# A change to a kernel

A Trainium2 kernel in Tile. Each change is traced through the code before it is run; then its result is given, and at the end why.

## The inputs

From the reference program:

~~~python
D_MODEL = 2048
BATCH = 1
SEQ = 1024
DEPTH = 1
D_MIX = D_MODEL
D_GMLP = D_MIX // 2
D_LRU = D_MIX - D_GMLP
CHUNK = 128
GMLP_HEAD_DIM = 128
N_GMLP_HEADS = D_GMLP // GMLP_HEAD_DIM
LRU_BLOCK = 128
N_LRU_BLOCKS = D_LRU // LRU_BLOCK
CONV_WIDTH = 4
LRU_C = 8.0
D_PLE = 256
EPS = 1e-6
D_IN_PROJ = 3 * D_GMLP + 2 * D_LRU
kernel_name = "hymba_gmlp_rglru_sandwich_ple"
_first_inputs = setup_inputs
_narrow_inputs = setup_inputs
~~~

The reference program's inputs, by name, type and shape:

~~~text
x: float32 [1, 1024, 2048]
p: float32 [1, 1, 1024, 256]
pre_g: float32 [1, 2048]
w_in: float32 [1, 2048, 5120]
gmlp_ln_g: float32 [1, 1024]
gmlp_ln_b: float32 [1, 1024]
gmlp_ws: float32 [1, 8, 128, 128]
gmlp_bs: float32 [1, 8, 128]
conv_w: float32 [1, 4, 1, 1024]
conv_b: float32 [1, 1024]
w_a: float32 [1, 8, 128, 128]
b_a: float32 [1, 8, 128]
w_x: float32 [1, 8, 128, 128]
b_x: float32 [1, 8, 128]
lam: float32 [1, 1024]
gmlp_out_g: float32 [1, 1024]
lru_out_g: float32 [1, 1024]
w_out: float32 [1, 2048, 2048]
post_g: float32 [1, 2048]
w_pe: float32 [1, 256, 2048]
w_pg: float32 [1, 2048, 2048]
~~~

## The kernel

This version passes the check below. Parts that the changes do not touch are left out, as marked.

~~~python
from contextlib import ExitStack
import concourse.bass as bass
import concourse.tile as tile
from concourse import mybir
from concourse.masks import make_identity
from concourse._compat import with_exitstack
F32 = mybir.dt.float32
F32R = mybir.dt.float32r
AF = mybir.ActivationFunctionType
ALU = mybir.AluOpType
P = 128
T = 1024
D = 2048
TH = 512
NH = 8
NC = 4
EPS = 1e-6
N_RAW = 5
N_HL = 3
N_ACT = 32
N_LD = 4
N_H = 8
_COLS = [("pre_g", 16), ("ln_g", 8), ("ln_b", 8), ("conv_w", 32), ("conv_b", 8), ("b_a", 8),
         ("b_x", 8), ("lam", 8), ("gmlp_out_g", 8), ("lru_out_g", 8), ("post_g", 16)]
_OFF = {}
# ... lines 26 to 29 left out
NCOL = _n
TWOS = (2, 2, 2, 2)
ONES = (1,) * 8
SET2 = (2, 1, 1, 1, 1, 2)
SET2_END = (2, 1, 1, 1, 1, 1, 1)
PAIRS = ((2, 2), (2, 2))
W_AHEAD = 2
A_AHEAD = 3
@with_exitstack
def block_kernel(ctx: ExitStack, tc: tile.TileContext, xq, pT, w_v, w_l1, w_l2, w_u1, w_u2, w_o1, w_o2, w_g1,
                 w_g2, w_e, wsT, w_ax, cols, bs, outq):
    nc = tc.nc
    cpool = ctx.enter_context(tc.tile_pool(name="const", bufs=1))
    pool = ctx.enter_context(tc.tile_pool(name="work", bufs=1))
    zp = ctx.enter_context(tc.tile_pool(name="zp", bufs=8, space=bass.MemoryType.PSUM))
    dpool = ctx.enter_context(tc.tile_pool(name="spill", bufs=1, space=bass.MemoryType.DRAM))
    HALF = [slice(0, TH), slice(TH, T)]
    load, store = nc.sync, nc.scalar
    def dram(name, *shape):
        return dpool.tile(list(shape), F32, name=name)
    def quarters(name):
        return [[dram(f"{name}{q}_{c}", P, 2, TH) for c in range(NC)] for q in range(4)]
    xn_d, y_d, yn_d, o_d, h_d = (quarters(n) for n in ("xn", "y", "yn", "o", "h"))
    m_d = [[dram(f"m{h}_{j}", P, TH) for j in range(2)] for h in range(NH)]
    pe_d = [dram(f"pe{u}", P, 4, TH) for u in range(NH)]
    def parts(name, n, names):
        return [{k: dram(f"{name}{u}_{k}", P, TH) for k in names} for u in range(n)]
    cv = cpool.tile([P, NCOL], F32, name="cv")
    ones_r = cpool.tile([P, P], F32R, name="ones_r")
    ones = ones_r.bitcast(F32)
    ident = cpool.tile([P, P], F32, name="ident")
    def col(name, i):
        o = _OFF[name] + i
        return cv[:, o:o + 1]
    def t_raw():
        return pool.tile([P, T], F32, tag="raw", bufs=N_RAW, name="w_raw")
    def t_act(name, dtype=F32, shape=(P, 2, TH)):
        return pool.tile(list(shape), dtype, tag="act", bufs=N_ACT, name=name)
    def t_ld(name, shape=(P, 2, TH), dtype=F32):
        return pool.tile(list(shape), dtype, tag="ld", bufs=N_LD, name=name)
    def t_h(name):
        return pool.tile([P, TH], F32, tag="h", bufs=N_H, name=name)
    def psum(name="z"):
        return zp.tile([P, TH], F32, tag="z", name=name)
    def sub(out, a, b, engine=None):
        (engine or nc.vector).tensor_tensor(out=out, in0=a, in1=b, op=ALU.subtract)
    def add(out, a, b, engine=None):
        (engine or nc.vector).tensor_tensor(out=out, in0=a, in1=b, op=ALU.add)
    def mul(out, a, b, engine=None):
        (engine or nc.vector).tensor_tensor(out=out, in0=a, in1=b, op=ALU.mult)
    def copy(out, src):
        nc.scalar.activation(out=out, in_=src, func=AF.Copy)
    def split(hi, lo, src):
        copy(hi, src)
        sub(lo, src, hi.bitcast(F32))
    def rsqrt_small(dst, src, n):
        s = cpool.tile([P, n], F32, tag=f"rs_s{n}", bufs=2, name="rs_s")
# ... lines 87 to 92 left out
    def rms_small(accs, n, dst):
        m = dst.shape[1]
        ps = psum("g")
# ... lines 96 to 99 left out
        v = cpool.tile([P, m], F32, tag=f"rms_v{m}", bufs=2, name="rms_v")
# ... lines 101 to 103 left out
    def spread(src, dst):
        hi = cpool.tile([P, 4], F32R, tag="sp_hi", bufs=2, name="sp_hi")
        lo = cpool.tile([P, 4], F32R, tag="sp_lo", bufs=2, name="sp_lo")
        split(hi, lo, src)
        dgs = []
        for r in (hi, lo):
            dgs.append(pool.tile([P, 4, P], F32R, tag="h", bufs=N_H, name="diag"))
# ... lines 111 to 113 left out
        ps = psum("g")
# ... lines 115 to 118 left out
    def add_sq(acc, src, first, tmp=None):
        if first:
            nc.scalar.activation(out=acc, in_=src, func=AF.Square)
        else:
            tmp = t_h("sq") if tmp is None else tmp
            nc.scalar.activation(out=tmp, in_=src, func=AF.Square)
            add(acc, acc, tmp, nc.gpsimd)
    smalls = {}
    def norm(accs, n, s, j, wait):
        yield wait
        small = cpool.tile([P, 4], F32, tag="small", bufs=4, name="small")
        smalls[j] = small
        rms_small(accs, n, small)
        yield 1
        dst = pool.tile([P, TH], F32, tag="s", bufs=4, name="s")
        yield from spread(small, dst)
        s[j] = dst
    marks, steps, tasks, early = [], [], [], {}
    def load_late(out, src):
        ins = load.dma_start(out=out, in_=src)
        if marks:
            tc.add_manual_dep(ins.ins, marks[-1].ins.name,
                              mybir.DependencyInfo(mybir.DependencyClass.Sync, mybir.DependencyReason.DATA),
                              reason="load_late")
    def spawn(task):
        wait(task, [0, task])
# ... lines 145 to 162 left out
        def __init__(self, prep, mm, post=None, acts=()):
            self.prep, self.mm, self.post, self.acts = prep, mm, post, list(acts)
            self.hl = None
            steps.append(self)
    def issue():
# ... lines 168 to 184 left out
        while tasks:
            tick()
    def weights(src, start=False):
        raw = t_raw()
        if start:
            for c in HALF:
                load.dma_start(out=raw[:, c], in_=src[:, c])
        else:
            load.dma_start(out=raw, in_=src)
        return raw
    def heads(raw, start=False):
        hl = pool.tile([P, 2, T], F32R, tag="hl", bufs=N_HL, name="w_hl")
        for c in HALF if start else (slice(0, T),):
            split(hl[:, 0, c], hl[:, 1, c], raw[:, c])
        return hl
    class Acts:
        def __init__(self, name, fetch, t2_d=None, t1_d=None, made_t=False, wide=None):
            self.fetch, self.made, self.made_t, self.wide = fetch, {}, made_t, wide or t_ld
            self.t2_d = t2_d or [dram(f"{name}t2_{c}", P, 2, TH) for c in range(NC)]
            self.t1_d = t1_d
        def put(self, v, c, src):
            a = t_act("a" + v + "h", F32R), t_act("a" + v + "l", F32R)
            split(a[0], a[1], src)
            self.made[v, c] = a
        def again(self, d, c):
            t = t_ld("t")
            load_late(t, d[c])
            return t
        def make(self, v, c):
            if (v, c) in self.made:
                return
            if v in ("11", "21"):
                self.put(v, c, self.fetch({"11": 0, "21": 2}[v], c))
            elif v in ("T1", "T2"):
                if self.made_t:
                    self.put(v, c, self.again(self.t2_d if v == "T2" else self.t1_d, c))
                    return
                x11, x12 = self.fetch(0, c), self.fetch(1, c, self.wide)
                sub(x11, x12, x11)
                x22 = self.fetch(3, c, self.wide)
                t2 = t_ld("t2")
                sub(t2, x22, x11)
                store.dma_start(out=self.t2_d[c], in_=t2)
                self.put("T2", c, t2)
                if self.t1_d is not None:
                    store.dma_start(out=self.t1_d[c], in_=x11)
                self.put("T1", c, x11)
            elif v in ("T3", "22"):
                x12, x22 = self.fetch(1, c), self.fetch(3, c)
                sub(x12, x22, x12)
                self.put("T3", c, x12)
                self.put("22", c, x22)
            else:
                x21, t2 = self.fetch(2, c), self.again(self.t2_d, c)
                sub(x21, x21, t2)
                self.put("T4", c, x21)
        def calls(self, v, cs):
            return [lambda v=v, c=c: self.make(v, c) for c in cs]
    class Group:
        def __init__(self, w, n, acts):
            self.w, self.n, self.acts = w, n, acts
            self.raws = {}
        def raw(self, q, j):
            return weights(self.w[j, q])
        def step(self, get, v, j, prep, fresh=True, post=None):
            m = 8 // self.n
            def mm(hl):
                pss = get()
                for i in range(m):
                    kp = j * m + i
                    a = [x[:, kp % 2] for x in self.acts.made[v, kp // 2]]
                    for n, (w, x) in enumerate(((0, 0), (1, 0), (0, 1))):
                        for u, ps in enumerate(pss):
                            o = (i * self.n + u) * P
                            ins = nc.tensor.matmul(ps, lhsT=hl[:, w, o:o + P], rhs=a[x],
                                                   start=fresh and kp == 0 and n == 0,
                                                   stop=kp == 7 and n == 2, skip_group_check=True)
                            if (i, n, u) == (0, 0, 0):
                                marks.append(ins)
            return Step(prep, mm, (lambda: [f() for f in post]) if post else None,
                        self.acts.calls(v, range(j * m // 2, (j * m + m + 1) // 2)))
        def bank(self):
            pss = []
            def get():
                if not pss:
                    pss.extend(psum() for _ in range(self.n))
                return pss
            return get
        def each(self, f, get, last):
            return [lambda u=u: f(u, get()[u]) for u in range(self.n)] if last else []
        def set1a(self, p2):
            tiles, end = range(self.n), self.n - 1
            pb = self.bank()
            for j in tiles:
                self.step(pb, "21", j, lambda j=j: heads(self.raw(1, j)), True, self.each(p2, pb, j == end))
        def set1b(self, p1):
            tiles, end = range(self.n), self.n - 1
            self.pa = self.bank()
            for j in tiles:
                self.step(self.pa, "11", j, lambda j=j: heads(self.raw(0, j)), True,
                          self.each(p1, self.pa, j == end))
        def set1c(self, u2, u4):
            tiles, end, s1 = range(self.n), self.n - 1, {}
            def prep_t2(j):
                a21, a22, a11 = self.raw(2, j), self.raw(3, j), self.raw(0, j)
                add(a21, a21, a22)
                sub(a22, a21, a11)
                s1[j] = a21
                return heads(a22)
            for j in tiles:
                self.step(self.pa, "T2", j, lambda j=j: prep_t2(j), False, self.each(u2, self.pa, j == end))
            for j in tiles:
                self.step(self.pa, "T1", j, lambda j=j: heads(s1.pop(j)), False,
                          self.each(u4, self.pa, j == end))
        def set2(self, p7, p74, p3, late=True):
            tiles, r = range(self.n), self.raws
            end = self.n - 1
            pa, pb = self.bank(), self.bank()
            first = len(steps)
            def prep_t3(j):
                a11, a21 = self.raw(0, j), self.raw(2, j)
                sub(a11, a11, a21)
                r["s3", j] = a11
                return heads(a11)
            def prep_22(j):
                a12 = self.raw(1, j)
                if late:
                    r["22", j] = self.raw(3, j)
                a22 = r["22", j] if late else r.pop(("22", j))
                sub(a12, a12, a22, nc.gpsimd)
                add(a12, a12, r.pop(("s3", j)))
                return heads(a12)
# ... lines 317 to 332 left out
            return steps[first:]
    def groups(w, sizes, acts):
        at = 0
        for n in sizes:
            yield at, Group(w[at:at + n], n, acts)
            at += n
    def set1(w, sets, acts, make):
        at = 0
        for sizes in sets:
            first, both = len(steps), []
            for n in sizes:
                both.append((Group(w[at:at + n], n, acts), make(at, n)))
                at += n
            for g, f in both:
                g.set1a(f.p2)
            for g, f in both:
                g.set1b(f.p1)
            for g, f in both:
                g.set1c(f.u2, f.u4)
        return steps[first:]
    def ahead(at, calls):
        for i, f in enumerate(calls):
            early.setdefault(at[i * len(at) // len(calls)], []).append(f)
    class First1:
        def __init__(self, d, at, done):
            self.d, self.at, self.done, self.t = d, at, done, {}
        def p2(self, u, ps):
            self.t[u] = t_h("c11")
            copy(self.t[u], ps)
        def p1(self, u, ps):
            t = self.t[u]
            add(t, t, ps)
            self.done(self.at + u, t)
        def put(self, k, u, ps):
            t = t_h(k)
            copy(t, ps)
            store.dma_start(out=self.d[self.at + u][k], in_=t)
        def u2(self, u, ps):
            self.put("u2", u, ps)
        def u4(self, u, ps):
            self.put("u4", u, ps)
    class Last2:
        def __init__(self, d, at, n, done):
            self.d, self.at, self.n, self.done, self.t = d, at, n, done, {}
        def load(self):
            for u in range(self.n):
                for k in ("u4", "u2"):
                    self.t[u, k] = t_h(k)
                    load_late(self.t[u, k], self.d[self.at + u][k])
        def p7(self, u, ps):
            t = t_h("c22")
            add(t, self.t[u, "u4"], ps)
            self.done(self.at + u, 3, t)
        def p74(self, u, ps):
            t = self.t[u, "u2"]
            add(t, t, ps)
            self.done(self.at + u, 2, t)
# ... lines 390 to 393 left out
        def run(self, group, late=True):
            some = group.set2(self.p7, self.p74, self.p3, late)
            some[0].acts.append(self.load)
            return some
    store.dma_start(out=cv, in_=cols)
    make_identity(nc, ident)
    nc.vector.tensor_scalar(out=ones_r, in0=ident, scalar1=0.0, scalar2=1.0, op0=ALU.mult, op1=ALU.add)
    cs = cpool.tile([P, 8], F32, name="cs")
    ncs = cpool.tile([P, 8], F32, name="ncs")
    def softplus8():
        lam = cv[:, _OFF["lam"]:_OFF["lam"] + 8]
        y, z, z2, q = (cpool.tile([P, 8], F32, name=f"lam_{n}") for n in ("y", "z", "z2", "q"))
# ... lines 406 to 439 left out
    st = cpool.tile([P, 8, 2, 6], F32, name="st")
# ... lines 441 to 450 left out
    def v_pass(j, n):
        pss = []
        def mm(i, c, hl, a):
            if not pss:
                pss.extend(psum() for _ in range(4))
            for e in range(2):
                for m, (x, w) in enumerate(((0, 0), (0, 1), (1, 0))):
                    for b, ps in enumerate(pss):
                        ins = nc.tensor.matmul(ps, lhsT=a[x][:, e, b * P:(b + 1) * P],
                                               rhs=hl[:, w, e * TH:(e + 1) * TH],
                                               start=(i, c, e, m) == (0, 0, 0, 0),
                                               stop=(i, c, e, m) == (1, NC - 1, 1, 2))
                        if (e, m, b) == (0, 0, 0):
                            marks.append(ins)
        def out(b):
            has(rb, j)
            t = t_h("v")
            nc.scalar.activation(out=t, in_=pss[b], func=AF.Gelu_apprx_tanh, scale=smalls[j][:, b:b + 1])
            nc.vector.bn_stats(out=st[:, 4 * j + b, n], in_=t)
            store.dma_start(out=v_d[4 * j + b][:, n], in_=t)
# ... lines 471 to 493 left out
        return steps[-len(order):]
    def fetch_x(q, c, new=t_ld):
        t = new("xn")
        if (q, c) not in xr:
# ... lines 498 to 503 left out
                                           in1=has(rb, q % 2), op0=ALU.mult, op1=ALU.mult)
        store.dma_start(out=xn_d[q][c], in_=t)
        return t
    xt1_d = [dram(f"xt1_{c}", P, 2, TH) for c in range(NC)]
    ax1 = Acts("x", fetch_x, t1_d=xt1_d)
    v_pass(0, 0)
    v_pass(0, 1)
    v_pass(1, 0)
    first = len(steps)
    v_pass(1, 1)
    steps[first].acts.append(softplus8)
    ahead(range(first, first + 8), ax1.calls("21", range(NC)) + ax1.calls("11", range(NC)))
    first = len(steps)
    l_d = parts("l", NH, ("c11", "u2", "u4"))
    u_d = parts("u", NH, ("p7", "p74", "p3"))
    set1(w_l1, PAIRS, ax1, lambda at, n: First1(
        l_d, at, lambda u, t: store.dma_start(out=l_d[u]["c11"], in_=t)))
    def mixing():
# ... lines 522 to 529 left out
        mv = cpool.tile([P, 8, 2], F32, name="mv")
        var = cpool.tile([P, 8], F32, name="var")
        rv = cpool.tile([P, 8], F32, name="rv")
# ... lines 533 to 563 left out
                store.dma_start(out=m_d[h][j], in_=m)
                if h % 2:
                    yield 1
    ax2 = Acts("x", fetch_x, t2_d=ax1.t2_d)
    ahead(range(first, first + 8, 2), ax1.calls("T2", range(NC)))
    first = len(steps) - 8
    ahead([first - 1], [lambda: spawn(mixing())])
    ahead(range(first, first + 8, 2), ax2.calls("T3", range(NC)))
    acc = {}
    def new_acc(name):
        acc[name] = pool.tile([P, T], F32, tag="acc", bufs=1, name=name)
    class Lru:
        def __init__(self, b):
            self.b = b
        def load(self):
            b = self.b
            if b == 0:
                new_acc("b")
            self.xb, self.g = t_act("xb"), t_act("gb")
            load_late(self.xb[:, 0], l_d[b]["c11"])
            load_late(self.xb[:, 1], l_d[b]["u4"])
            load_late(self.g[:, 0], l_d[b]["u2"])
            wg = cpool.tile([P, 2 * P], F32, tag="wg", bufs=1, name="wg")
            load_late(wg, w_ax[b])
            self.wgs = cpool.tile([P, 2, 2 * P], F32R, tag="wgs", bufs=1, name="wgs")
            split(self.wgs[:, 0], self.wgs[:, 1], wg)
        def p7(self, u, ps):
            add(self.g[:, 1], self.xb[:, 1], ps)
        def p74(self, u, ps):
            add(self.g[:, 0], self.g[:, 0], ps)
        def p3(self, u, ps):
# ... lines 595 to 638 left out
    s_b, s_a, s_o = {}, {}, {}
    def put_u(h, k):
        def f(u, ps):
            t = t_h(k)
            copy(t, ps)
            store.dma_start(out=u_d[h][k], in_=t)
        return f
    for at in range(NH + 1):
# ... lines 647 to 649 left out
            some[0].acts.append(l.load)
        if at > 0:
            some = Group(w_u2[at - 1:at], 1, ax2).set2(*(put_u(at - 1, k) for k in ("p7", "p74", "p3")))
    ax3 = Acts("x", fetch_x, t2_d=ax1.t2_d, t1_d=xt1_d, made_t=True)
    ahead(range(len(steps) - 2, len(steps)), ax3.calls("21", range(NC)))
    class LastU:
        def __init__(self, at, n):
            self.at, self.n, self.t, self.squares = at, n, {}, []
        def load(self, j):
            for n in range(self.n):
                h = self.at + n
                for k in ("p3", "p7") if j else ("p74",):
                    self.t[n, k] = t_h(k)
                    load_late(self.t[n, k], u_d[h][k])
                self.t[n, j] = t_h("m")
                load_late(self.t[n, j], m_d[h][j])
        def gated(self, n, j, u, g):
            h, m = self.at + n, self.t.pop((n, j))
            nc.scalar.activation(out=u, in_=u, func=AF.Gelu_apprx_tanh)
            mul(m, m, u)
            nc.scalar.activation(out=u, in_=g, func=AF.Sigmoid)
            mul(g, g, u)
            mul(m, m, g)
            store.dma_start(out=y_d[j][h // 2][:, h % 2], in_=m)
            if (h, j) == (0, 0):
                new_acc("a")
            if self.at + self.n < NH:
                add_sq(acc["a"][:, HALF[j]], m, h == 0, u)
                return
            nc.scalar.activation(out=u, in_=m, func=AF.Square)
            self.squares.append(u)
            if h == NH - 1:
                spawn(norm([acc["a"][:, HALF[j]], *self.squares], D // 2, s_a, j, 1))
                self.squares = []
        def p2(self, n, ps):
            self.t[n] = t_h("u0")
            copy(self.t[n], ps)
        def p1(self, n, ps):
            add(self.t[n], self.t[n], ps)
        def u2(self, n, ps):
            g = self.t.pop((n, "p74"))
            add(g, g, ps)
            self.gated(n, 0, self.t.pop(n), g)
        def u4(self, n, ps):
            u1, g1 = self.t.pop((n, "p3")), self.t.pop((n, "p7"))
            add(g1, g1, ps)
            add(u1, u1, ps)
            self.gated(n, 1, u1, g1)
    lasts = []
    def last_u(at, n):
        lasts.append(LastU(at, n))
        return lasts[-1]
    first = len(steps)
    set1(w_u1, ((2, 2), (2,), (2,)), ax3, last_u)
    for l, n in zip(lasts, (8, 12, 20, 28)):
        for j in range(2):
            steps[first + n + 2 * j].acts.append(lambda l=l, j=j: l.load(j))
    normed = set()
    def fetch_y(q, c, new=t_ld):
        t = new("y")
        if (q, c) in normed:
            load_late(t, yn_d[q][c])
            return t
        normed.add((q, c))
        load_late(t, y_d[q][c])
        i, j = q // 2, q % 2
        s = has(s_b if i else s_a, j)
        for e in range(2):
            nc.vector.scalar_tensor_tensor(out=t[:, e], in0=t[:, e],
                                           scalar=col("lru_out_g" if i else "gmlp_out_g", 2 * c + e),
                                           in1=s, op0=ALU.mult, op1=ALU.mult)
        store.dma_start(out=yn_d[q][c], in_=t)
        return t
    o_u = parts("ou", NH, ("u2", "u4"))
    started = set()
    def done_o(u, q, t, last=None):
        store.dma_start(out=o_d[q][u // 2][:, u % 2], in_=t)
        j = q % 2
        if last is not None:
            sq = t_h("sq")
            nc.scalar.activation(out=sq, in_=t, func=AF.Square)
            last.setdefault(j, []).append(sq)
            if len(last[j]) == (2, 4)[j]:
                spawn(norm([acc["o"][:, HALF[j]], *last[j]], D, s_o, j, 1))
            return
        if j not in started and not started:
            new_acc("o")
        add_sq(acc["o"][:, HALF[j]], t, j not in started)
        started.add(j)
    ay1 = Acts("y", fetch_y, wide=t_act)
    ahead(range(len(steps) - 6, len(steps) - 2), ay1.calls("21", range(NC)))
    first = len(steps)
    set1(w_o1, PAIRS, ay1, lambda at, n: First1(o_u, at, lambda u, t: done_o(u, 0, t)))
    ahead(range(first + 3, first + 7), ay1.calls("T2", range(NC)))
    ay2 = Acts("y", fetch_y, t2_d=ay1.t2_d)
    ahead(range(len(steps) - 8, len(steps), 2), ay2.calls("T3", range(NC)))
    last_sq = {}
    for at, g in groups(w_o2, SET2, ay2):
        last = last_sq if at + g.n == NH else None
        some = Last2(o_u, at, g.n, lambda u, q, t, last=last: done_o(u, q, t, last)).run(g, at + g.n < NH)
    pa = []
    def make_p():
        for k in range(2):
            t = t_ld("p")
            load_late(t, pT[k].rearrange("p (j t) -> p j t", j=2))
            pa.append((t_act("pah", F32R), t_act("pal", F32R)))
            split(pa[k][0], pa[k][1], t)
    some[0].acts.append(make_p)
    first = len(steps)
    def mm_e(n, hl):
        for b in (2 * n, 2 * n + 1):
            pss = [psum(), psum()]
            for k in range(2):
                o = ((b % 4) * 2 + k) * P
                for i, (w, x) in enumerate(((0, 0), (1, 0), (0, 1))):
                    for j, ps in enumerate(pss):
                        ins = nc.tensor.matmul(ps, lhsT=hl[:, w, o:o + P], rhs=pa[k][x][:, j],
                                               start=k == 0 and i == 0, stop=k == 1 and i == 2)
                        if (b, k, i, j) == (2 * n, 0, 0, 0):
                            marks.append(ins)
            t = t_act("pe")
            for j, ps in enumerate(pss):
                copy(t[:, j], ps)
            store.dma_start(out=pe_d[b % 8][:, 2 * (b // 8):2 * (b // 8) + 2], in_=t)
    we = {}
    def prep_e(n):
        if n % 2 == 0:
            we[0] = heads(weights(w_e[n // 2]))
        return we[0]
    for n in range(8):
        Step(lambda n=n: prep_e(n), lambda hl, n=n: mm_e(n, hl))
    normed_h = set()
    def fetch_h(q, c, new=t_ld):
        t = new("h")
        if (q, c) in normed_h:
# ... lines 785 to 795 left out
        add(t, t, x)
        store.dma_start(out=h_d[q][c], in_=t)
        return t
    z_u = parts("zu", NH, ("u2", "u4"))
    phs = {}
    def load_ph(u, q):
        ph = phs[u, q] = t_ld("ph")
        load_late(ph[:, 0], pe_d[u][:, q])
        load_late(ph[:, 1], h_d[q][u // 2][:, u % 2])
    def done_z(u, q, t):
        ph = phs.pop((u, q))
        nc.scalar.activation(out=t, in_=t, func=AF.Sigmoid)
        mul(t, t, ph[:, 0])
        add(t, t, ph[:, 1])
        store.dma_start(out=outq[q, u], in_=t)
    def ph_calls(at, n, q):
        return [lambda u=u: load_ph(u, q) for u in range(at, at + n)]
    ah1 = Acts("h", fetch_h, wide=t_act)
    first = len(steps)
    ahead(range(first - 7, first - 1), ah1.calls("21", range(NC)) + ah1.calls("11", range(NC)))
    ahead(range(first - 1, first + 7, 2), ah1.calls("T2", range(NC)))
    set1(w_g1, PAIRS, ah1, lambda at, n: First1(z_u, at, lambda u, t: done_z(u, 0, t)))
    for at, n in ((0, 5), (2, 7), (4, 21), (6, 23)):
        steps[first + n].acts.extend(ph_calls(at, 2, 0))
    ah2 = Acts("h", fetch_h, t2_d=ah1.t2_d)
    ahead(range(len(steps) - 8, len(steps), 2), ah2.calls("T3", range(NC)))
    for at, g in groups(w_g2, SET2_END, ah2):
        some = Last2(z_u, at, g.n, done_z).run(g)
        for i, q in enumerate((3, 1, 2)):
            some[(i + 1) * g.n - 1].acts.extend(ph_calls(at, g.n, q))
    issue()
def kernel(**inputs):
    import numpy as np
    import concourse.bacc as bacc
    from concourse.bass_utils import run_bass_kernel_spmd
    f = {k: np.asarray(v) for k, v in inputs.items()}
    def units(n1, n2, k1, k2, sizes):
        tiles = []
        at = 0
        for n in sizes:
            m = 8 // n
            for j in range(n):
                kq = []
                for w in (n1, n2):
                    for k in (k1, k2):
                        a = w[k + j * m * P:k + (j + 1) * m * P, at * P:(at + n) * P]
                        kq.append(a.reshape(m, P, n * P).transpose(1, 0, 2).reshape(P, T))
                tiles.append(np.stack(kq))
            at += n
        return np.stack(tiles)
# ... lines 846 to 853 left out
    o_n = (w_out[:, :1024], w_out[:, 1024:], 0, 1024)
# ... lines 855 to 868 left out
    arrays = {
# ... lines 870 to 873 left out
        "w_l2": units(xb, gb, 0, 1024, ONES),
        "w_u1": units(u, ga, 0, 1024, TWOS),
        "w_u2": units(u, ga, 0, 1024, ONES),
        "w_o1": units(*o_n, TWOS),
        "w_o2": units(*o_n, SET2),
        "w_g1": units(*g_n, TWOS),
        "w_g2": units(*g_n, SET2_END),
        "w_e": f["w_pe"][0].reshape(2, P, 4, 4, P).transpose(2, 1, 3, 0, 4).reshape(4, P, T),
        "wsT": f["gmlp_ws"][0].transpose(2, 0, 1),
        "w_ax": np.concatenate([f["w_a"][0], f["w_x"][0]], axis=2),
        "cols": np.concatenate([cols[n] for n, _ in _COLS], axis=1),
# ... lines 885 to 888 left out
    args = [nc.dram_tensor(k, v.shape, mybir.dt.from_np(v.dtype), kind="ExternalInput").ap()
            for k, v in arrays.items()]
    args.append(nc.dram_tensor("outq", (4, NH, P, TH), F32, kind="ExternalOutput").ap())
# ... lines 892 to 897 left out
~~~

## The check

Each version is built for the chip and then run in the instruction-level simulator with its race detector on. The run must end, and the outputs must be finite and agree with the reference within bounds. A version can fail by a data race, a semaphore race, a deadlock, NaN or inf, wrong values, a read of memory that it has not written, or a refusal by the build. The simulator fills memory that was never written with NaN and refuses most reads of bytes that still belong to an earlier tile. Tile gives a tile its slot at its first write; tiles of one tag take their slots in the order in which the code first writes them, while other ready work may be reordered; a deadlock over slots is found when the kernel is built.

## Change 1, to the kernel above

~~~diff
--- before.py
+++ after.py
@@ -30,13 +30,12 @@
 NCOL = _n
 TWOS = (2, 2, 2, 2)
 ONES = (1,) * 8
-SET2 = (2, 1, 1, 1, 1, 2)
 SET2_END = (2, 1, 1, 1, 1, 1, 1)
 PAIRS = ((2, 2), (2, 2))
 W_AHEAD = 2
 A_AHEAD = 3
 @with_exitstack
-def block_kernel(ctx: ExitStack, tc: tile.TileContext, xq, pT, w_v, w_l1, w_l2, w_u1, w_u2, w_o1, w_o2, w_g1,
+def block_kernel(ctx: ExitStack, tc: tile.TileContext, xq, pT, w_v, w_l1, w_l2, w_u1, w_u2, w_o, w_g1,
                  w_g2, w_e, wsT, w_ax, cols, bs, outq):
     nc = tc.nc
     cpool = ctx.enter_context(tc.tile_pool(name="const", bufs=1))
@@ -51,7 +50,6 @@
         return [[dram(f"{name}{q}_{c}", P, 2, TH) for c in range(NC)] for q in range(4)]
     xn_d, y_d, yn_d, o_d, h_d = (quarters(n) for n in ("xn", "y", "yn", "o", "h"))
     m_d = [[dram(f"m{h}_{j}", P, TH) for j in range(2)] for h in range(NH)]
-    pe_d = [dram(f"pe{u}", P, 4, TH) for u in range(NH)]
     def parts(name, n, names):
         return [{k: dram(f"{name}{u}_{k}", P, TH) for k in names} for u in range(n)]
     cv = cpool.tile([P, NCOL], F32, name="cv")
@@ -198,10 +196,10 @@
             split(hl[:, 0, c], hl[:, 1, c], raw[:, c])
         return hl
     class Acts:
-        def __init__(self, name, fetch, t2_d=None, t1_d=None, made_t=False, wide=None):
-            self.fetch, self.made, self.made_t, self.wide = fetch, {}, made_t, wide or t_ld
-            self.t2_d = t2_d or [dram(f"{name}t2_{c}", P, 2, TH) for c in range(NC)]
-            self.t1_d = t1_d
+        def __init__(self, name, fetch, t_d=None, made_t=False, wide=None, three=False):
+            self.fetch, self.made, self.made_t, self.three = fetch, {}, made_t, three
+            self.wide, self.keep_t1 = wide or t_ld, True
+            self.t1_d, self.t2_d = t_d or [[dram(f"{name}t{n}_{c}", P, 2, TH) for c in range(NC)] for n in (1, 2)]
         def put(self, v, c, src):
             a = t_act("a" + v + "h", F32R), t_act("a" + v + "l", F32R)
             split(a[0], a[1], src)
@@ -215,10 +213,9 @@
                 return
             if v in ("11", "21"):
                 self.put(v, c, self.fetch({"11": 0, "21": 2}[v], c))
+            elif v == "T1" and self.three or v in ("T1", "T2") and self.made_t:
+                self.put(v, c, self.again(self.t2_d if v == "T2" else self.t1_d, c))
             elif v in ("T1", "T2"):
-                if self.made_t:
-                    self.put(v, c, self.again(self.t2_d if v == "T2" else self.t1_d, c))
-                    return
                 x11, x12 = self.fetch(0, c), self.fetch(1, c, self.wide)
                 sub(x11, x12, x11)
                 x22 = self.fetch(3, c, self.wide)
@@ -226,14 +223,18 @@
                 sub(t2, x22, x11)
                 store.dma_start(out=self.t2_d[c], in_=t2)
                 self.put("T2", c, t2)
-                if self.t1_d is not None:
+                if self.keep_t1:
                     store.dma_start(out=self.t1_d[c], in_=x11)
-                self.put("T1", c, x11)
+                if not self.three:
+                    self.put("T1", c, x11)
+            elif v == "22" and self.three:
+                self.put(v, c, self.fetch(3, c))
             elif v in ("T3", "22"):
                 x12, x22 = self.fetch(1, c), self.fetch(3, c)
                 sub(x12, x22, x12)
                 self.put("T3", c, x12)
-                self.put("22", c, x22)
+                if not self.three:
+                    self.put("22", c, x22)
             else:
                 x21, t2 = self.fetch(2, c), self.again(self.t2_d, c)
                 sub(x21, x21, t2)
@@ -243,7 +244,7 @@
     class Group:
         def __init__(self, w, n, acts):
             self.w, self.n, self.acts = w, n, acts
-            self.raws = {}
+            self.raws, self.s1 = {}, {}
         def raw(self, q, j):
             return weights(self.w[j, q])
         def step(self, get, v, j, prep, fresh=True, post=None):
@@ -283,19 +284,52 @@
             for j in tiles:
                 self.step(self.pa, "11", j, lambda j=j: heads(self.raw(0, j)), True,
                           self.each(p1, self.pa, j == end))
+        def weights_t2(self, j, keep=()):
+            a21, a22, a11 = self.raw(2, j), self.raw(3, j), self.raw(0, j)
+            add(a21, a21, a22)
+            sub(a22, a21, a11)
+            if keep:
+                for k, t in (("s1", a21), ("s2", a22)):
+                    if k in keep:
+                        store.dma_start(out=keep[k][j], in_=t)
+            else:
+                self.s1[j] = a21
+            return heads(a22)
         def set1c(self, u2, u4):
-            tiles, end, s1 = range(self.n), self.n - 1, {}
-            def prep_t2(j):
-                a21, a22, a11 = self.raw(2, j), self.raw(3, j), self.raw(0, j)
-                add(a21, a21, a22)
-                sub(a22, a21, a11)
-                s1[j] = a21
-                return heads(a22)
+            tiles, end = range(self.n), self.n - 1
             for j in tiles:
-                self.step(self.pa, "T2", j, lambda j=j: prep_t2(j), False, self.each(u2, self.pa, j == end))
+                self.step(self.pa, "T2", j, lambda j=j: self.weights_t2(j), False, self.each(u2, self.pa, j == end))
             for j in tiles:
-                self.step(self.pa, "T1", j, lambda j=j: heads(s1.pop(j)), False,
+                self.step(self.pa, "T1", j, lambda j=j: heads(self.s1.pop(j)), False,
                           self.each(u4, self.pa, j == end))
+        def set1d(self, u2, keep):
+            tiles, end = range(self.n), self.n - 1
+            for j in tiles:
+                self.step(self.pa, "T2", j, lambda j=j: self.weights_t2(j, keep), False,
+                          self.each(u2, self.pa, j == end))
+        def middle(self, p7, p74):
+            tiles, end = range(self.n), self.n - 1
+            pa = self.bank()
+            def prep_t3(j):
+                a11, a21 = self.raw(0, j), self.raw(2, j)
+                sub(a11, a11, a21)
+                return heads(a11)
+            for j in tiles:
+                self.step(pa, "T3", j, lambda j=j: prep_t3(j), True, self.each(p7, pa, j == end))
+            for j in tiles:
+                self.step(pa, "T4", j, lambda j=j: heads(self.raw(3, j)), False, self.each(p74, pa, j == end))
+        def last(self, keep, p5, p53=None):
+            tiles, end = range(self.n), self.n - 1
+            pa = self.bank()
+            def prep_22(j):
+                a12, s2 = self.raw(1, j), weights(keep["s2"][j])
+                sub(a12, a12, s2)
+                return heads(a12)
+            for j in tiles:
+                self.step(pa, "T1", j, lambda j=j: heads(weights(keep["s1"][j])), True, self.each(p5, pa, j == end))
+            if p53 is not None:
+                for j in tiles:
+                    self.step(pa, "22", j, lambda j=j: prep_22(j), False, self.each(p53, pa, j == end))
         def set2(self, p7, p74, p3, late=True):
             tiles, r = range(self.n), self.raws
             end = self.n - 1
@@ -336,8 +370,8 @@
         for n in sizes:
             yield at, Group(w[at:at + n], n, acts)
             at += n
-    def set1(w, sets, acts, make):
-        at = 0
+    def set1(w, sets, acts, make, keep=None):
+        at = k = 0
         for sizes in sets:
             first, both = len(steps), []
             for n in sizes:
@@ -348,8 +382,14 @@
             for g, f in both:
                 g.set1b(f.p1)
             for g, f in both:
-                g.set1c(f.u2, f.u4)
+                if keep is None:
+                    g.set1c(f.u2, f.u4)
+                else:
+                    g.set1d(f.u2, keep[k])
+                    k += 1
         return steps[first:]
+    def places(name, names):
+        return [{k: [dram(f"{name}{k}{g}_{j}", P, T) for j in range(2)] for k in names} for g in range(4)]
     def ahead(at, calls):
         for i, f in enumerate(calls):
             early.setdefault(at[i * len(at) // len(calls)], []).append(f)
@@ -504,8 +544,7 @@
                                            in1=has(rb, q % 2), op0=ALU.mult, op1=ALU.mult)
         store.dma_start(out=xn_d[q][c], in_=t)
         return t
-    xt1_d = [dram(f"xt1_{c}", P, 2, TH) for c in range(NC)]
-    ax1 = Acts("x", fetch_x, t1_d=xt1_d)
+    ax1 = Acts("x", fetch_x)
     v_pass(0, 0)
     v_pass(0, 1)
     v_pass(1, 0)
@@ -515,7 +554,7 @@
     ahead(range(first, first + 8), ax1.calls("21", range(NC)) + ax1.calls("11", range(NC)))
     first = len(steps)
     l_d = parts("l", NH, ("c11", "u2", "u4"))
-    u_d = parts("u", NH, ("p7", "p74", "p3"))
+    u_d = parts("u", NH, ("p7", "p74", "p3", "u2"))
     set1(w_l1, PAIRS, ax1, lambda at, n: First1(
         l_d, at, lambda u, t: store.dma_start(out=l_d[u]["c11"], in_=t)))
     def mixing():
@@ -564,7 +603,7 @@
                 store.dma_start(out=m_d[h][j], in_=m)
                 if h % 2:
                     yield 1
-    ax2 = Acts("x", fetch_x, t2_d=ax1.t2_d)
+    ax2 = Acts("x", fetch_x, (ax1.t1_d, ax1.t2_d))
     ahead(range(first, first + 8, 2), ax1.calls("T2", range(NC)))
     first = len(steps) - 8
     ahead([first - 1], [lambda: spawn(mixing())])
@@ -650,21 +689,31 @@
             some[0].acts.append(l.load)
         if at > 0:
             some = Group(w_u2[at - 1:at], 1, ax2).set2(*(put_u(at - 1, k) for k in ("p7", "p74", "p3")))
-    ax3 = Acts("x", fetch_x, t2_d=ax1.t2_d, t1_d=xt1_d, made_t=True)
+    ax3 = Acts("x", fetch_x, (ax1.t1_d, ax1.t2_d), made_t=True)
     ahead(range(len(steps) - 2, len(steps)), ax3.calls("21", range(NC)))
     class LastU:
         def __init__(self, at, n):
             self.at, self.n, self.t, self.squares = at, n, {}, []
-        def load(self, j):
+        def part(self, n, k, src, t=None):
+            self.t[n, k] = t_h(k) if t is None else t
+            load_late(self.t[n, k], src)
+        def load_1(self):
+            for n in range(self.n):
+                both = t_act("p74m")
+                self.part(n, "p74", u_d[self.at + n]["p74"], both[:, 0])
+                self.part(n, "m", m_d[self.at + n][0], both[:, 1])
+        def load_2(self):
             for n in range(self.n):
                 h = self.at + n
-                for k in ("p3", "p7") if j else ("p74",):
-                    self.t[n, k] = t_h(k)
-                    load_late(self.t[n, k], u_d[h][k])
-                self.t[n, j] = t_h("m")
-                load_late(self.t[n, j], m_d[h][j])
-        def gated(self, n, j, u, g):
-            h, m = self.at + n, self.t.pop((n, j))
+                both = t_act("p37")
+                self.t[n, "both"] = both
+                for i, k in enumerate(("p3", "p7")):
+                    load_late(both[:, i], u_d[h][k])
+                both = t_act("u2m")
+                self.part(n, "u2", u_d[h]["u2"], both[:, 0])
+                self.part(n, "m", m_d[h][1], both[:, 1])
+        def gated(self, n, j, u, g, t):
+            h, m = self.at + n, self.t.pop((n, "m"))
             nc.scalar.activation(out=u, in_=u, func=AF.Gelu_apprx_tanh)
             mul(m, m, u)
             nc.scalar.activation(out=u, in_=g, func=AF.Sigmoid)
@@ -674,36 +723,47 @@
             if (h, j) == (0, 0):
                 new_acc("a")
             if self.at + self.n < NH:
-                add_sq(acc["a"][:, HALF[j]], m, h == 0, u)
+                add_sq(acc["a"][:, HALF[j]], m, h == 0, t)
                 return
-            nc.scalar.activation(out=u, in_=m, func=AF.Square)
-            self.squares.append(u)
+            nc.scalar.activation(out=t, in_=m, func=AF.Square)
+            self.squares.append(t)
             if h == NH - 1:
                 spawn(norm([acc["a"][:, HALF[j]], *self.squares], D // 2, s_a, j, 1))
                 self.squares = []
         def p2(self, n, ps):
-            self.t[n] = t_h("u0")
-            copy(self.t[n], ps)
+            self.t[n, "u0"] = t_h("u0")
+            copy(self.t[n, "u0"], ps)
         def p1(self, n, ps):
-            add(self.t[n], self.t[n], ps)
+            u = self.t[n, "u0"]
+            add(u, u, ps)
         def u2(self, n, ps):
-            g = self.t.pop((n, "p74"))
+            t = t_h("u2")
+            copy(t, ps)
+            store.dma_start(out=u_d[self.at + n]["u2"], in_=t)
+            g, u = self.t.pop((n, "p74")), self.t.pop((n, "u0"))
             add(g, g, ps)
-            self.gated(n, 0, self.t.pop(n), g)
-        def u4(self, n, ps):
-            u1, g1 = self.t.pop((n, "p3")), self.t.pop((n, "p7"))
-            add(g1, g1, ps)
-            add(u1, u1, ps)
-            self.gated(n, 1, u1, g1)
+            self.gated(n, 0, u, g, u)
+        def p5(self, n, ps):
+            t, both = self.t.pop((n, "u2")), self.t.pop((n, "both"))
+            add(t, t, ps)
+            add(both, both, t.unsqueeze(1).broadcast_to([P, 2, TH]))
+            self.gated(n, 1, both[:, 0], both[:, 1], t)
     lasts = []
     def last_u(at, n):
         lasts.append(LastU(at, n))
         return lasts[-1]
+    keep_u = places("u", ("s1",))
     first = len(steps)
-    set1(w_u1, ((2, 2), (2,), (2,)), ax3, last_u)
-    for l, n in zip(lasts, (8, 12, 20, 28)):
-        for j in range(2):
-            steps[first + n + 2 * j].acts.append(lambda l=l, j=j: l.load(j))
+    set1(w_u1, PAIRS, ax3, last_u, keep_u)
+    for l, n in zip(lasts, (8, 10, 20, 22)):
+        steps[first + n].acts.append(l.load_1)
+    first = len(steps)
+    ahead(range(first - 8, first, 2), ax3.calls("T1", range(NC)))
+    for l, k in zip(lasts, keep_u):
+        g = Group(None, l.n, ax3)
+        n = len(steps)
+        g.last(k, l.p5)
+        steps[n].acts.append(l.load_2)
     normed = set()
     def fetch_y(q, c, new=t_ld):
         t = new("y")
@@ -720,64 +780,74 @@
                                            in1=s, op0=ALU.mult, op1=ALU.mult)
         store.dma_start(out=yn_d[q][c], in_=t)
         return t
-    o_u = parts("ou", NH, ("u2", "u4"))
-    started = set()
-    def done_o(u, q, t, last=None):
+    o_u = parts("ou", NH, ("u2", "w"))
+    started, squares = set(), {0: [], 1: []}
+    def done_o(u, q, t):
         store.dma_start(out=o_d[q][u // 2][:, u % 2], in_=t)
         j = q % 2
-        if last is not None:
+        if u >= NH - 2 and q > 0:
             sq = t_h("sq")
             nc.scalar.activation(out=sq, in_=t, func=AF.Square)
-            last.setdefault(j, []).append(sq)
-            if len(last[j]) == (2, 4)[j]:
-                spawn(norm([acc["o"][:, HALF[j]], *last[j]], D, s_o, j, 1))
+            squares[j].append(sq)
+            if len(squares[j]) == (2, 4)[j]:
+                spawn(norm([acc["o"][:, HALF[j]], *squares[j]], D, s_o, j, 1))
             return
-        if j not in started and not started:
+        if not started:
             new_acc("o")
         add_sq(acc["o"][:, HALF[j]], t, j not in started)
         started.add(j)
-    ay1 = Acts("y", fetch_y, wide=t_act)
-    ahead(range(len(steps) - 6, len(steps) - 2), ay1.calls("21", range(NC)))
+    class OutO:
+        def __init__(self, at, n):
+            self.at, self.n, self.t = at, n, {}
+            self.first = First1(o_u, at, lambda u, t: done_o(u, 0, t))
+            self.p2, self.p1, self.u2 = self.first.p2, self.first.p1, self.first.u2
+        def load(self, *ks):
+            for n in range(self.n):
+                for k in ks:
+                    self.t[n, k] = t_h(k)
+                    load_late(self.t[n, k], o_u[self.at + n][k])
+        def p7(self, n, ps):
+            t = t_h("w")
+            add(t, self.t[n, "u2"], ps)
+            store.dma_start(out=o_u[self.at + n]["w"], in_=t)
+        def p74(self, n, ps):
+            t = self.t.pop((n, "u2"))
+            add(t, t, ps)
+            done_o(self.at + n, 2, t)
+        def p5(self, n, ps):
+            t = self.t.pop((n, "w"))
+            add(t, t, ps)
+            done_o(self.at + n, 3, t)
+        def p53(self, n, ps):
+            t = self.t.pop((n, "u2"))
+            add(t, t, ps)
+            done_o(self.at + n, 1, t)
+    outs = []
+    def out_o(at, n):
+        outs.append(OutO(at, n))
+        return outs[-1]
+    ay = Acts("y", fetch_y, wide=t_act, three=True)
     first = len(steps)
-    set1(w_o1, PAIRS, ay1, lambda at, n: First1(o_u, at, lambda u, t: done_o(u, 0, t)))
-    ahead(range(first + 3, first + 7), ay1.calls("T2", range(NC)))
-    ay2 = Acts("y", fetch_y, t2_d=ay1.t2_d)
-    ahead(range(len(steps) - 8, len(steps), 2), ay2.calls("T3", range(NC)))
-    last_sq = {}
-    for at, g in groups(w_o2, SET2, ay2):
-        last = last_sq if at + g.n == NH else None
-        some = Last2(o_u, at, g.n, lambda u, q, t, last=last: done_o(u, q, t, last)).run(g, at + g.n < NH)
-    pa = []
-    def make_p():
-        for k in range(2):
-            t = t_ld("p")
-            load_late(t, pT[k].rearrange("p (j t) -> p j t", j=2))
-            pa.append((t_act("pah", F32R), t_act("pal", F32R)))
-            split(pa[k][0], pa[k][1], t)
-    some[0].acts.append(make_p)
+    ahead(range(first - 8, first - 4), ay.calls("21", range(NC)))
+    ahead(range(first - 4, first), ay.calls("11", range(NC)))
+    ahead(range(first - 7, first, 2), [lambda c=c: fetch_y(3, c) for c in range(NC)])
+    ahead(range(first + 3, first + 7), ay.calls("T2", range(NC)))
+    keep_o = places("o", ("s1", "s2"))
+    set1(w_o, PAIRS, ay, out_o, keep_o)
     first = len(steps)
-    def mm_e(n, hl):
-        for b in (2 * n, 2 * n + 1):
-            pss = [psum(), psum()]
-            for k in range(2):
-                o = ((b % 4) * 2 + k) * P
-                for i, (w, x) in enumerate(((0, 0), (1, 0), (0, 1))):
-                    for j, ps in enumerate(pss):
-                        ins = nc.tensor.matmul(ps, lhsT=hl[:, w, o:o + P], rhs=pa[k][x][:, j],
-                                               start=k == 0 and i == 0, stop=k == 1 and i == 2)
-                        if (b, k, i, j) == (2 * n, 0, 0, 0):
-                            marks.append(ins)
-            t = t_act("pe")
-            for j, ps in enumerate(pss):
-                copy(t[:, j], ps)
-            store.dma_start(out=pe_d[b % 8][:, 2 * (b // 8):2 * (b // 8) + 2], in_=t)
-    we = {}
-    def prep_e(n):
-        if n % 2 == 0:
-            we[0] = heads(weights(w_e[n // 2]))
-        return we[0]
-    for n in range(8):
-        Step(lambda n=n: prep_e(n), lambda hl, n=n: mm_e(n, hl))
+    ahead(range(first - 9, first - 5), ay.calls("T3", range(NC)))
+    ahead(range(first - 4, first), ay.calls("T4", range(NC)))
+    for o in outs:
+        n = len(steps)
+        Group(w_o[o.at:o.at + o.n], o.n, ay).middle(o.p7, o.p74)
+        steps[n].acts.append(lambda o=o: o.load("u2"))
+    ahead(range(first + 2, first + 14), ay.calls("T1", range(NC)) + ay.calls("22", range(NC)))
+    first = len(steps)
+    for o, k in zip(outs, keep_o):
+        n = len(steps)
+        Group(w_o[o.at:o.at + o.n], o.n, ay).last(k, o.p5, o.p53)
+        steps[n].acts.append(lambda o=o: o.load("w"))
+        steps[n + 2].acts.append(lambda o=o: o.load("u2"))
     normed_h = set()
     def fetch_h(q, c, new=t_ld):
         t = new("h")
@@ -796,33 +866,78 @@
         add(t, t, x)
         store.dma_start(out=h_d[q][c], in_=t)
         return t
-    z_u = parts("zu", NH, ("u2", "u4"))
-    phs = {}
-    def load_ph(u, q):
-        ph = phs[u, q] = t_ld("ph")
-        load_late(ph[:, 0], pe_d[u][:, q])
-        load_late(ph[:, 1], h_d[q][u // 2][:, u % 2])
-    def done_z(u, q, t):
-        ph = phs.pop((u, q))
-        nc.scalar.activation(out=t, in_=t, func=AF.Sigmoid)
-        mul(t, t, ph[:, 0])
-        add(t, t, ph[:, 1])
-        store.dma_start(out=outq[q, u], in_=t)
-    def ph_calls(at, n, q):
-        return [lambda u=u: load_ph(u, q) for u in range(at, at + n)]
+    z_u = parts("zu", NH, ("c11", "u2", "u4"))
     ah1 = Acts("h", fetch_h, wide=t_act)
+    ah1.keep_t1 = False
+    ahead(range(first + 4, first + 15), ah1.calls("21", range(NC)) + ah1.calls("11", range(NC)))
     first = len(steps)
-    ahead(range(first - 7, first - 1), ah1.calls("21", range(NC)) + ah1.calls("11", range(NC)))
-    ahead(range(first - 1, first + 7, 2), ah1.calls("T2", range(NC)))
-    set1(w_g1, PAIRS, ah1, lambda at, n: First1(z_u, at, lambda u, t: done_z(u, 0, t)))
-    for at, n in ((0, 5), (2, 7), (4, 21), (6, 23)):
-        steps[first + n].acts.extend(ph_calls(at, 2, 0))
-    ah2 = Acts("h", fetch_h, t2_d=ah1.t2_d)
-    ahead(range(len(steps) - 8, len(steps), 2), ah2.calls("T3", range(NC)))
+    ahead(range(first + 3, first + 11, 2), ah1.calls("T2", range(NC)))
+    set1(w_g1, ((2, 2, 2), (2,)), ah1, lambda at, n: First1(
+        z_u, at, lambda u, t: store.dma_start(out=z_u[u]["c11"], in_=t)))
+    ah2 = Acts("h", fetch_h, (ah1.t1_d, ah1.t2_d))
+    ahead(range(len(steps) - 5, len(steps) - 1), ah2.calls("T3", range(NC)))
+    pa = []
+    def make_p():
+        for k in range(2):
+            t = t_ld("p")
+            load_late(t, pT[k].rearrange("p (j t) -> p j t", j=2))
+            pa.append((t_act("pah", F32R), t_act("pal", F32R)))
+            split(pa[k][0], pa[k][1], t)
+    class OutZ(Last2):
+        def __init__(self, at, n):
+            Last2.__init__(self, z_u, at, n, None)
+            self.h, self.hl, self.e = {}, {}, {}
+        def load_e(self):
+            if not pa:
+                make_p()
+            for u in range(self.n):
+                raw = t_raw()
+                load_late(raw[:, 0:TH], w_e[self.at + u])
+                self.hl[u] = t_act("we", F32R)
+                split(self.hl[u][:, 0], self.hl[u][:, 1], raw[:, 0:TH])
+        def load_h(self):
+            for u in range(self.n):
+                at = self.at + u
+                for i in range(2):
+                    t = t_ld("hz")
+                    for j in range(2):
+                        load_late(t[:, j], h_d[2 * i + j][at // 2][:, at % 2])
+                        self.h[u, 2 * i + j] = t[:, j]
+                self.t[u, "c11"] = t_h("c11")
+                load_late(self.t[u, "c11"], z_u[at]["c11"])
+        def product_e(self, q):
+            i, j = q // 2, q % 2
+            for u in range(self.n):
+                ps = self.e[u, q] = psum("e")
+                for k in range(2):
+                    o = (2 * i + k) * P
+                    for n, (w, x) in enumerate(((0, 0), (1, 0), (0, 1))):
+                        nc.tensor.matmul(ps, lhsT=self.hl[u][:, w, o:o + P], rhs=pa[k][x][:, j],
+                                         start=k == 0 and n == 0, stop=k == 1 and n == 2)
+        def out(self, u, q, t):
+            nc.scalar.activation(out=t, in_=t, func=AF.Sigmoid)
+            mul(t, t, self.e.pop((u, q)))
+            add(t, t, self.h.pop((u, q)))
+            store.dma_start(out=outq[q, self.at + u], in_=t)
+        def run(self, group):
+            self.done = lambda u, q, t: self.out(u - self.at, q, t)
+            some, n = group.set2(self.p7, self.p74, self.p3), self.n
+            some[0].acts.append(self.load)
+            some[0].acts.append(self.load_e)
+            some[n - 1].acts.append(self.load_h)
+            for i, q in enumerate((3, 1, 2)):
+                s = some[(i + 1) * n - 1]
+                s.mm = lambda hl, s=s, q=q, mm=s.mm: (self.product_e(q), mm(hl))
+            def zero(mm=some[n].mm):
+                def f(hl):
+                    self.product_e(0)
+                    mm(hl)
+                    for u in range(n):
+                        self.out(u, 0, self.t.pop((u, "c11")))
+                return f
+            some[n].mm = zero()
     for at, g in groups(w_g2, SET2_END, ah2):
-        some = Last2(z_u, at, g.n, done_z).run(g)
-        for i, q in enumerate((3, 1, 2)):
-            some[(i + 1) * g.n - 1].acts.extend(ph_calls(at, g.n, q))
+        OutZ(at, g.n).run(g)
     issue()
 def kernel(**inputs):
     import numpy as np
@@ -874,11 +989,10 @@
         "w_l2": units(xb, gb, 0, 1024, ONES),
         "w_u1": units(u, ga, 0, 1024, TWOS),
         "w_u2": units(u, ga, 0, 1024, ONES),
-        "w_o1": units(*o_n, TWOS),
-        "w_o2": units(*o_n, SET2),
+        "w_o": units(*o_n, TWOS),
         "w_g1": units(*g_n, TWOS),
         "w_g2": units(*g_n, SET2_END),
-        "w_e": f["w_pe"][0].reshape(2, P, 4, 4, P).transpose(2, 1, 3, 0, 4).reshape(4, P, T),
+        "w_e": f["w_pe"][0].reshape(2, P, 2, NH, P).transpose(3, 1, 2, 0, 4).reshape(NH, P, TH),
         "wsT": f["gmlp_ws"][0].transpose(2, 0, 1),
         "w_ax": np.concatenate([f["w_a"][0], f["w_x"][0]], axis=2),
         "cols": np.concatenate([cols[n] for n, _ in _COLS], axis=1),
~~~

### Trace

1. Hunks in order.
 - SET2 and the `w_o1`/`w_o2` arguments give way to one `w_o`. The `pe_d` spill goes.
 - `Acts` takes `t_d` (t1 and t2 spills) and `three`, and has `keep_t1`.
 - `Group` gains `weights_t2`, `set1d`, `middle`, `last`. `set1` gains `keep`, and `places` makes DRAM homes for s1 and s2.
 - `ax1`, `ax2`, `ax3` follow the new signature. `u_d` gains "u2".
 - `LastU` moves operands from tag h to tag act and runs T1 in a separate pass.
 - The o-projection becomes `OutO` in three passes.
 - The g-projection becomes sets (2,2,2) and (2,). `OutZ` computes the e-product in PSUM and loads `hz` in tag ld and `we` in tag act.
 - `kernel` repacks `w_e` and drops one weight array.
 - No pool depth changes: raw 5, act 32, ld 4, h 8, PSUM 8.

2. Arguments. The dict order `w_u2, w_o, w_g1, w_g2, w_e` matches the signature. `w_e` is reshaped to (k, P, i, u, 128) and transposed to (u, P, i, k, 128), 512 columns. `o = (2 * i + k) * P` selects block (i, k), and column block 8i+u with row half q=2i+j is the old `pe_d[b % 8]` placement.

3. Algebra of o. "11" then "T2" accumulate in `self.pa`, giving U2 = P1+P6. `middle` makes P7 (weights a11−a21), so `w` = U2+P7. Then T4, stored as x21−t2 with weight a22, adds −P4, and `p74` gives C21 (q=2). `last` makes P5, so w+P5 = C22 (q=3). Then a12−s2 with "22" adds P3, and u2+P5+P3 = C12 (q=1). All four quadrants are right.

4. Algebra of u. `u2` stores U2 and finishes `p74`. `p5` forms t = U2+P5 and adds it to p3 and p7 in one op. The old `u4` added `ps` holding the same U2+P5 to each, so the values agree. The operand `t.unsqueeze(1).broadcast_to([P, 2, TH])` is a step-0 middle dimension in SBUF, partition dimension intact, two SBUF inputs on VectorE starting at the same partition. It is a legal pattern.

5. Are spills written before they are read? `t1_d` of `ax1` and `ay` is stored under `keep_t1`. `ah1` sets `keep_t1 = False`, and `ah2` asks only T3, 22 and T4, which read only `t2_d`. `keep_u` holds s1 alone and `last` for u has `p53=None`, so s2 is not read. `keep_o` holds both. `set1d` uses `keep[k]` with k running 0..3 over both sets; each group has n=2, matching two places per entry. `z_u["c11"]` is stored by the First1 callback.

6. Norm order. `squares[0]` fills with q=2 of u=6,7 at the end of `middle`. Calls for "21" and "11" of `ah1` (q=2 and q=0, j=0) begin at step 4 of `last`. `squares[1]` fills in the last step of `last`. T2 of `ah1` needs j=1 and is placed at first+3, the same distance that `ay1` T2 had from the last `s_a` step in the old code. The bodies of `has`, `tick` and `wait` are left out; only the distance can be compared.

7. Act slots, 8 per operand kind.
 - u: 21+11+T2 = 24, load_1 adds 4. T1 is placed at steps 16 to 22, and 21 is last used at 15.
 - o: T3 at steps 15..18 makes 32, and T4 at 20..23 reuses slots of 21 and 11, which end at 15 and 19.
 - `middle`: T3+T4+T1+22 = 32. `last`: T1+22 plus `ah1` 21+11 = 32, once T3/T4 are free.
 - g1: 21+11 = 16, T2/T1 of c=0..2 make 28, x12 and x22 make 30 once the `x2` tile that `fetch_h` adds to each is freed by its `add`, T2 of c=3 makes 32. T1 of c=3 takes the slots of x12 and x22, already consumed by `sub`. No slot waits on later work.
 - g2: T3+22 take the slots of 21 and 11 (last used at steps 25 and 27 of 32). `pa` (4) and `we` (2) take T2's, free after 29. With T4 the total in the first group is 30, plus one `we` ahead.

8. Ld slots in `OutZ`. `load_h` for n=2 writes four `hz` tiles, which is all of N_LD=4. T4 then wants x21 and t2 in the same tag. Is T4 stuck behind `hz`? Each `hz` tile holds q=2i and 2i+1. The i=0 tiles hold q=0 and q=1. q=0 goes out inside the wrapped `some[n].mm` at step 2, and q=1 is tied to step 3 by `enumerate((3, 1, 2))`. T4 comes at steps 4 and 5.

9. The set2 step list is partly left out, but `prep_22` pops s3 from `prep_t3` and keeps a22 for later, and both versions bind index 2 to q=2, whose post is `p74`. That fits T3, 22, T4. So two `hz` slots come free before T4's matmul, and x21 plus t2 need exactly two. The "22" operands of steps 2 and 3 come from the T3 calls already made, so they need no ld slot. Group 1's two `hz` come after T4's tiles in tag order and take slots that T4 frees. The suspicion closes with no spare slot.

10. H slots.
 - g1's first set holds six c11 at once, leaving two, and two norm `diag` tiles fit.
 - `OutO` in `last`: w 2, u2 2, next w 2, sq 2 = 8, each freed by its own step's work.
 - `OutZ` with n=2: u4 and u2 4, c11 2, c22 2 = 8. Before those, First1's u2 and u4 puts pass two at a time beside six, each freed by its store.

11. PSUM. The three-group set holds six `pa` banks from set1b. The next set's `pb` takes two, and its `pa` follows group 0's release at step 15. In `OutZ` step 2: pa 2, e3 2 (read out at step 1), e0 2, pb 2 = 8; e1 at step 3 takes e3's banks. The e-tiles are separate tiles with their own `start`, and a bank holds one tile, so no first matmul clears another group's bits. `mul(t, t, self.e.pop((u, q)))` has one PSUM input on VectorE, within the Trainium skill's PSUM page limit of one.

12. Reading `pa` between T3 and T4 in `middle` (p7, then accumulation without `start`): the skill's PSUM page allows a synchronised read of a partial sum, and Tile orders same-bank accesses. The next matmul without `start` adds, as intended.

13. Wrappers for n=1: `some[1]` is both the q=1 step and `some[n]`, so `zero` wraps the already wrapped mm. It produces e0, then e1, then the matmul, then the q=0 outputs; e1 is popped by the post. `s` and `mm` are bound by defaults, so no late binding.

14. Raw slots. `weights_t2` with keep uses three and holds none past its stores. `prep_22` uses two. `load_e` uses n, consumed by `split`. Five suffice.

15. Acc tag, bufs=1. "o" is created at the first `done_o`, step 5 of the o set, after T2's request at first+3 needs `s_a[1]`, whose norm reads "a" last. `started` is empty only once, so one "o" exists. HALF[1] is first written directly by q=3, u=0.

16. Weighing. No certain fault appears. The riskiest access is the four `hz` tiles against T4's ld loads; the pairing of q=0 with q=1 in one tile closes it, given the order 3, 1, 2. A slot deadlock is the main residual risk, since the issue loop is unprinted. The forecast is a pass.

Verdict before the run: it passes the check (chance of passing: 75 in 100).

### Result

The version passed the check.

## Why change 1 passed

A near version deadlocked:

~~~text
DeadlockException: Deadlock detected!
Tile p74_5659 (needed by I-5660, InstDMACopy from kernel.py::136) is waiting for a slot of tag 'h' of pool 'work' (bufs=8); all of that tag's slots are held by m_5565, m_5569, p74_5563, p74_5567, u0_5435, u0_5437, u0_5511, u0_5513.
Tile z_6010 (needed by I-6012, InstMatmult from kernel.py::260) is waiting for a slot of tag 'z' (without tag= or offset=, a tile's tag is its name) of pool 'zp' (bufs=8); all of that tag's slots are held by z_5520, z_5521, z_5621, z_5622, z_5876, z_5877, z_5940, z_5941.
[cut]
~~~

From that version to this one:

~~~diff
--- before.py
+++ after.py
@@ -700,6 +700,7 @@
         def load_1(self):
             for n in range(self.n):
-                self.part(n, "p74", u_d[self.at + n]["p74"])
-                self.part(n, "m", m_d[self.at + n][0])
+                both = t_act("p74m")
+                self.part(n, "p74", u_d[self.at + n]["p74"], both[:, 0])
+                self.part(n, "m", m_d[self.at + n][0], both[:, 1])
         def load_2(self):
             for n in range(self.n):
@@ -709,6 +710,7 @@
                 for i, k in enumerate(("p3", "p7")):
                     load_late(both[:, i], u_d[h][k])
-                self.part(n, "u2", u_d[h]["u2"])
-                self.part(n, "m", m_d[h][1])
+                both = t_act("u2m")
+                self.part(n, "u2", u_d[h]["u2"], both[:, 0])
+                self.part(n, "m", m_d[h][1], both[:, 1])
         def gated(self, n, j, u, g, t):
             h, m = self.at + n, self.t.pop((n, "m"))
@@ -845,5 +847,6 @@
         n = len(steps)
         Group(w_o[o.at:o.at + o.n], o.n, ay).last(k, o.p5, o.p53)
-        steps[n].acts.append(lambda o=o: o.load("w", "u2"))
+        steps[n].acts.append(lambda o=o: o.load("w"))
+        steps[n + 2].acts.append(lambda o=o: o.load("u2"))
     normed_h = set()
     def fetch_h(q, c, new=t_ld):
~~~

The near version broke on tag `h` during `set1(w_u1, PAIRS, ax3, last_u, keep_u)`. By the T2 steps, two groups of two hold four `u0` tiles. The new `u2` asks for another `h` tile, `t = t_h("u2")`, before `gated` can release the group's `p74`, `m` and `u0`.

In the near version `load_1` also took `p74` and `m` from `h`. The message lists exactly that: two `m`, two `p74` and four `u0`, eight of eight, with the next group's `p74_5659` waiting. Loads run ahead of the matmuls, so that load likely stands in front of the first group's `u2` in tag order. Even without it, `t_h("u2")` would find no ninth slot, and only the code behind it frees any: `add(g, g, ps)` reads from VectorE the PSUM bank that `copy(t, ps)` reads from ScalarE, and Tile keeps such a pair in order. The `z_6010` wait is likely a consequence.

Here `both = t_act("p74m")` puts both operands into one tile of tag `act`. `h` then holds four `u0` and up to two `u2` tiles, six of eight, and each `u2` tile leaves after its store. The other two hunks of the repair ease `h` in later passes, which the message does not name.

The rule comes from the code (`N_H = 8`, one tag) and the message: tiles whose release needs a later tile of the same tag must not fill all of its slots. In the kernel before the change the old `u2` took no `h` tile; it added into `p74` and passed `u0` on.

On a chip. No chip run of this version is shown, and a pass in the simulator leaves that open.

The trace in hindsight. The forecast was right, but no step counted tag `h` in the u phase, where the near version broke. Step 1 noted the move "from tag h to tag act" and step 7 found room in `act` for the tiles of `load_1`, but did not count those of `load_2`; step 10 counted g1, `OutO` in `last` and `OutZ` only.

Step 10 is false in "each freed by its own step's work": for the last `OutO` group, the `sq` tiles made by `p5` stay in `squares[1]` until `p53` brings it to four and `norm` reads them.

Steps 6, 8, 9 and 11 lean on the partly unseen `set2`, `has`, `tick` or `wait`. The pass settles in the simulator the doubts over `ld`, PSUM and norm order.

To carry over. When a post-processing step gains a new tile of a tag, count that tag at that step, with the operands prefetched for this and the next group, and check that a slot is left for the new tile where it is needed to free the ones already held.
